# A change to a kernel

A Trainium2 kernel in Tile. Each change is traced through the code before it is run; then its result is given, and at the end why.

## The inputs

From the reference program:

~~~python
D_MODEL = 1024
BATCH = 1
SEQ = 256
DEPTH = 2
N_A_LAYERS = DEPTH // 2
N_B_LAYERS = DEPTH - N_A_LAYERS
D_FF = 2816
MOBA_HEADS = 16
MOBA_HEAD_DIM = D_MODEL // MOBA_HEADS
MOBA_BLOCK = 256
MOBA_TOPK = 3
MOBA_Q_CHUNK = 64
REL_BUCKETS = 32
REL_MAX_DIST = 128
MLA_HEADS = 16
MLA_Q_LORA = 384
MLA_KV_LORA = 256
MLA_NOPE = 64
MLA_ROPE = 32
MLA_V = 64
MLA_QK = MLA_NOPE + MLA_ROPE
ATTN_Q_BLOCK = 128
ROPE_BASE = 10000.0
EPS = 1e-6
NEG = -1e30
kernel_name = "yoco_moba_mla_macaron_adaln"
_drawn_inputs = setup_inputs
def setup_inputs(seed: int = 0) -> dict:
    key = jax.random.key(seed)
    ks = iter(jax.random.split(key, 32))
    D, F = D_MODEL, D_FF
    NA, NB = N_A_LAYERS, N_B_LAYERS
    def nrm(shape, fan_in, mult=1.0):
        return jax.random.normal(next(ks), shape, jnp.float32) * (mult * fan_in ** -0.5)
    def gain(shape):
        return 1.0 + 0.02 * jax.random.normal(next(ks), shape, jnp.float32)
    def small(shape, s=0.02):
        return s * jax.random.normal(next(ks), shape, jnp.float32)
    x = jax.random.normal(next(ks), (BATCH, SEQ, D), jnp.float32)
    c = jax.random.normal(next(ks), (BATCH, D), jnp.float32)
    offsets = jax.random.randint(next(ks), (BATCH,), 0, 1024, dtype=jnp.int32)
    positions = offsets[:, None] + jnp.arange(SEQ, dtype=jnp.int32)[None, :]
    return {
        "x": x,
        "c": c,
        "positions": positions,
        "ada_w": nrm((DEPTH, D, 9 * D), D, 0.5),
        "ada_b": small((DEPTH, 9 * D)),
        "norm_g": gain((DEPTH, 3, D)),
        "ffn_w_gate": nrm((DEPTH, 2, D, F), D),
        "ffn_w_up": nrm((DEPTH, 2, D, F), D),
        "ffn_w_down": nrm((DEPTH, 2, F, D), F),
        "rel_bias": small((REL_BUCKETS, MOBA_HEADS), 0.5),
        "moba_w_qkv": nrm((NA, D, 3 * MOBA_HEADS * MOBA_HEAD_DIM), D),
        "moba_q_g": gain((NA, MOBA_HEAD_DIM)),
        "moba_k_g": gain((NA, MOBA_HEAD_DIM)),
        "moba_w_o": nrm((NA, MOBA_HEADS * MOBA_HEAD_DIM, D), MOBA_HEADS * MOBA_HEAD_DIM),
        "kv_ada_w": nrm((D, 2 * D), D, 0.5),
        "kv_ada_b": small((2 * D,)),
        "kv_norm_g": gain((D,)),
        "w_dkv": nrm((D, MLA_KV_LORA + MLA_ROPE), D),
        "kv_a_norm_g": gain((MLA_KV_LORA,)),
        "w_uk": nrm((MLA_KV_LORA, MLA_HEADS * MLA_NOPE), MLA_KV_LORA),
        "w_uv": nrm((MLA_KV_LORA, MLA_HEADS * MLA_V), MLA_KV_LORA),
        "mla_k_g": gain((MLA_QK,)),
        "mla_w_dq": nrm((NB, D, MLA_Q_LORA), D),
        "mla_q_a_norm_g": gain((NB, MLA_Q_LORA)),
        "mla_w_uq": nrm((NB, MLA_Q_LORA, MLA_HEADS * MLA_QK), MLA_Q_LORA),
        "mla_q_g": gain((NB, MLA_QK)),
        "mla_w_o": nrm((NB, MLA_HEADS * MLA_V, D), MLA_HEADS * MLA_V),
    }
def setup_inputs(seed=0):
    import zlib
    import numpy as np
    out = dict(_drawn_inputs(seed))
    spreads = {}
    factors = {'ada_b': 2.707,
     'norm_g': 8.0,
     'moba_q_g': 8.0,
     'moba_k_g': 8.0,
     'kv_ada_b': 8.0,
     'kv_norm_g': 8.0,
     'kv_a_norm_g': 22.368,
     'mla_k_g': 23.12,
     'mla_q_a_norm_g': 8.0,
     'mla_q_g': 8.0}
    for name, (base, spread) in spreads.items():
        noise = np.random.default_rng([zlib.crc32(name.encode()), seed]).standard_normal(out[name].shape)
        drawn = base * np.exp(spread * noise) if base else spread * noise
        out[name] = __import__('jax').numpy.asarray(drawn.astype(out[name].dtype))
    for name, factor in factors.items():
        out[name] = (out[name] * factor).astype(out[name].dtype)
    return out
~~~

## The kernel

This version passes the check below. Parts that the changes do not touch are left out, as marked.

~~~python
import bisect
import heapq
import math
import random
from contextlib import ExitStack, contextmanager
import concourse.bass as bass
import concourse.tile as tile
from concourse import mybir
from concourse.masks import make_identity
from concourse._compat import with_exitstack
F32 = mybir.dt.float32
F32R = mybir.dt.float32r
BF16 = mybir.dt.bfloat16
I32 = mybir.dt.int32
AF = mybir.ActivationFunctionType
ALU = mybir.AluOpType
AX = mybir.AxisListType
PSUM = bass.MemoryType.PSUM
DRAM = bass.MemoryType.DRAM
P = 128
D = 1024
KD = D // P
S = 256
NT = S // P
F = 2816
KF = F // P
# ... lines 27 to 37 stand in the diff
FIRST_A = 1024
ADDING = 2.2
WHOLE = 2, 0, 0, 0, 0, 0, 0, 0
WARM = 9
FILL = 6
HALVES = 4
LAST = 3, 3, 3, 4.45
TURN = 5
H = 16
DH = 64
GH = 4
NG = H // GH
QL = 384
KVL = 256
RO = 32
HR = RO // 2
QK = 96
EPS = 1e-6
NEG = -1e30
NB = 32
# ... lines 58 to 85 left out
NK = KD * len(NORMS)
# ... lines 87 to 94 left out
def down_tiles(wd, steps, first, pairs, before):
    k, j = 0 if first else 2 * pairs, first + 2 * before
    for step in steps.split():
# ... lines 98 to 103 left out
def weight_tiles():
    for layer in range(2):
        for idx in range(2):
            wg, wu, wd = (("ffn_w_" + n, (layer, idx)) for n in ("gate", "up", "down"))
# ... lines 108 to 112 left out
            for f0 in range(FB if (layer, idx) != (0, 0) else B1 * P, F, S):
                for w in (wg, wu):
                    yield [(*w, f0)], 0, KD, min(S, F - f0)
                for _ in range(EARLY.get((layer, idx), {}).get(f0 // P + 2, 0)):
                    yield [(*wd, 0), (*wd, 512)], pair, 2, 512
                    pair += 2
            if (layer, idx) in STEPS:
                yield from down_tiles(wd, *[x[layer, idx] for x in (STEPS, PAIRED, PAIRS, BEFORE)])
# ... lines 121 to 146 left out
def lay_out(v):
    import numpy as np
    def tiled(w, kt):
        return w.reshape(kt, P, -1).transpose(1, 0, 2).reshape(-1)
    out = {"w": np.concatenate([
        tiled(np.concatenate([v[n][at][k0 * P:(k0 + kt) * P, c:c + cols] for n, at, c in parts], axis=1), kt)
        for parts, k0, kt, cols in weight_tiles()])}
    out["first"] = np.stack([v["ffn_w_" + n][0, 0, :, :B1 * P].reshape(KD, P, B1, P) for n in ("gate", "up")], axis=3)
    first = out["first"].reshape(KD, P, -1)
    out["first"] = np.concatenate([first[:, :, :FIRST_A].reshape(KD, -1), first[:, :, FIRST_A:].reshape(KD, -1)], axis=1)
    mats, cols, gates = [], np.zeros((P, 3, NK), np.float32), []
    for key, i in vectors():
# ... lines 159 to 166 left out
        else:
            c0 = NORMS.index(key) * KD
            cols[:, i, c0:c0 + KD] = b.reshape(KD, P).T
    gains = np.concatenate([v["norm_g"].reshape(6 * KD, P), v["kv_norm_g"].reshape(KD, P)])
    cols[:, 2] = gains.T
    c0 = NORMS.index((0, 0)) * KD
    out["near"] = np.concatenate([*[cols[:, i, c0:c0 + KD] for i in range(3)], v["c"].reshape(KD, P).T], axis=1)
# ... lines 174 to 180 left out
    out.update(ada=np.stack(mats), gates=np.concatenate(gates, axis=1), cols=np.concatenate([cols.reshape(P, -1), *more], axis=1))
# ... lines 182 to 187 left out
    return out
def bcast_row(ap, n, parts=P):
    return bass.AP(tensor=ap.tensor, offset=ap.offset, ap=[[0, parts], [1, n]])
WAKE = 100.0
BEGIN = {"PE": 740.0, "DVE": 820.0, "Activation": 740.0, "Pool": 740.0, "SP": 740.0}
FIRST_BYTE = 2300.0
PER_DMA = 50.0
SWITCH = 240.0
FROM_SHORT = 100.0
COLD = 4050.0
SETTLED = 14e3
FROM_NARROW = 5.2
TABLE = 1280.0
RATE = 330.0
FIRST_RATE = 409.5
FETCH = 19.0e3, 1250.0
FLIGHT = 8
HELD = 40e3
SOON = 600.0
# ... lines 207 to 212 stand in the diff
          (256.1, 4785), (286.18, 5435), (286.18, 5586), (286.18, 5792), (286.18, 5823), (286.18, 5869),
          (304.51, 6503), (297.63, 6565), (736.8, 25), (739.27, 45), (714.14, 80), (740.46, 105),
          (706.51, 216), (716.01, 233), (740.23, 326), (739.32, 470), (716.01, 613), (710.81, 652),
          (715.4, 690), (714.8, 974), (714.48, 1024), (739.4, 1111), (740.98, 1283), (714.48, 2144),
          (740.78, 2329), (768.3, 3678), (764.58, 3707), (780.82, 3771), (780.3, 3806), (691.62, 49179),
          (698.17, 95681), (706.04, 8876), (691.62, 8800), (691.62, 58621), (708.86, 51700), (704.47, 62287),
          (699.78, 50763), (712.42, 19487), (695.63, 22013), (715.14, 78796), (706.87, 57827),
          (709.7, 31537), (709.7, 59483), (709.46, 24293), (740.7, 68415), (740.37, 82308), (740.37, 94376),
          (743.3, 74160), (781.13, 61465), (811.88, 12545), (817.97, 81033), (818.88, 99701), (847.89, 5229),
          (848.2, 9745), (834.33, 10820), (846.71, 12792), (843.2, 16302), (849.45, 65274), (847.61, 74260),
          (843.84, 94964), (850.4, 40802), (843.74, 20747), (856.76, 78357), (847.55, 91862),
          (851.25, 94329), (841.89, 8946), (864.09, 27043), (873.33, 67171), (871.93, 67209),
          (923.47, 14765), (913.98, 46026), (908.15, 76061), (917.58, 7857), (931.73, 9518), (933.82, 81928),
          (916.28, 86272), (915.55, 99286), (919.2, 20280), (922.09, 95450), (919.94, 20364),
          (935.63, 39843), (930.65, 652), (934.33, 34680), (840.84, 36900), (708.86, 53708), (801.54, 3876),
          (830.26, 79151), (743.3, 30768), (709.71, 97589))
ENGINES = ("PE", "DVE", "Activation", "Pool", "SP")
def elements(ap):
    return math.prod(c for _, c in ap.ap[1:])
def duration(i, aps):
    kind, e = type(i).__name__, i.engine.name
    n = max([elements(x) for x in aps] or [0])
    if kind == "InstDMACopy":
        return (700.0 if e == "Pool" else 330.0), 0.0
    if e == "PE":
        if kind != "InstMatmult":
            return 12.0, 12.0
        cols, dt = elements(aps[-1]), i.ins[0].dtype
        if i.is_transpose:
            c = 109.0
        elif dt == F32R:
            c = max(256, cols) / 2.4 + 13.3
        elif dt == F32:
            c = 2 * max(112.0, cols / 1.2 + 2.5)
            if DH in (aps[-1].ap[0][1], aps[0].ap[0][1]):
                c /= 2
        else:
            c = max(29.3, cols / 2.4)
        return c, c + 165.0
    psum = any(x.tensor.space == PSUM for x in aps)
    if e == "DVE":
        if kind == "InstTensorScalarPtr":
            full = len([x for x in aps if elements(x) == n]) > 2
            d = 205.0 + (1.05 if full else 0.54) * n if n > 8 else 155.0
            if aps[-1].tensor.dtype == mybir.dt.bfloat16 and n > 8:
                d = 267.0 + 0.42 * n
            elif len(aps) > 3 and not full:
                d = 267.0 + 1.05 * n if n > 8 else d
        elif kind == "InstTensorCopy":
            d = 150.0 + (1.045 if psum else 0.53) * n
        elif kind == "InstMemset":
# ... lines 264 to 267 left out
    if e == "Activation":
        d = (165.0 if psum else 195.0) + 0.845 * n + 95.0 * (len(aps) - 2) + 15.0 * (len(i.outs) > 1)
        return (d - 110.0, d - 95.0) if len(aps) > 3 and len(i.outs) > 1 else (d - 110.0, d)
    if e == "Pool":
# ... lines 272 to 277 left out
class Order:
    def __init__(self, nc, tc, rank, held, late, anchor):
        self.tc, self.rank, self.held = tc, rank, held
        self.tiles = {t.name: t for t in tc.info.tiles}
        self.ins, self.pre, self.aps = [], [], []
        self.uses, self.opened, self.halves = {}, {}, 0
        closed, seen, masks = [], {}, {}
        for i in nc.cur_bb.bb.instructions:
            kind = type(i).__name__
            if kind == "BassTilePoolBoundary":
                if i.op == "release":
                    closed.append(i.bass_pool_name)
                else:
                    self.opened[i.bass_pool_name] = list(closed)
            elif kind != "InstRegisterMove":
                self.add(i, seen, masks)
        n = len(self.ins)
        sums = {}
        for k, (i, aps) in enumerate(zip(self.ins, self.aps)):
            if self.pe_mode(i, aps) == "short" and elements(aps[-1]) < P:
                sums.setdefault(aps[-1].tensor.name, []).append(k)
        for ks in sums.values():
            self.pre[ks[0]] = set().union(*[self.pre[k] for k in ks]).difference(ks)
        self.eng = [i.engine.name for i in self.ins]
        self.dma = [type(i).__name__ == "InstDMACopy" for i in self.ins]
# ... lines 303 to 308 stand in the diff
        self.npre = [len(p) for p in self.pre]
        for j, p in enumerate(self.pre):
            for i in p:
                self.succ[i].append(j)
        index = {i.name: k for k, i in enumerate(self.ins)}
        for x in late:
            if x in index:
                self.after[index[anchor]].append(index[x])
                self.npre[index[x]] += 1
        self.ring, self.bufs, self.rings, self.next_tile = {}, {}, {}, {}
        self.tiles_of = [[] for _ in range(n)]
        pools = {p.name: p for p in tc.info.pools}
        for name, us in self.uses.items():
            t = self.tiles[name]
            if t.space == DRAM:
                continue
            tag = str(t.tag).rsplit("_", 1)[0]
            pool = max((p for p in pools if tag.endswith("_" + p)), key=len)
            r = self.ring[name] = pool, tag
# ... lines 328 to 340 left out
    def add(self, i, seen, masks):
        me, pre, aps = len(self.ins), set(), []
        for out, xs in ((False, i.ins), (True, i.outs)):
            for ap in [x.bass_ap for x in xs if getattr(x, "bass_ap", None) is not None]:
                aps.append(ap)
                t = self.tiles.get(ap.tensor.name)
                if t is None:
                    continue
                if t.space == DRAM:
                    p0, m = ap.offset, 1
                    p1 = p0 + sum(abs(s) * (c - 1) for s, c in ap.ap) + 1
                elif t.space == PSUM:
# ... lines 353 to 367 left out
                for j, w, q0, q1, m2 in mine:
                    if (w or out or t.space == PSUM) and j != me and q0 < p1 and p0 < q1 and m & m2:
# ... lines 370 to 376 left out
        if i.engine.name == "PE":
            half = type(i).__name__ == "InstMatmult" and (DH in (aps[0].ap[0][1], aps[-1].ap[0][1]) or aps[1].ap[-1][0] == 0)
# ... lines 379 to 381 left out
        self.ins.append(i)
        self.pre.append(pre)
        self.aps.append(aps)
    def pe_mode(self, i, aps):
        if type(i).__name__ != "InstMatmult":
# ... lines 387 to 389 left out
        if i.ins[0].dtype == F32:
            return "half" if DH in (aps[-1].ap[0][1], aps[0].ap[0][1]) else "full"
        return "wide" if i.ins[0].dtype == F32R else "short"
    def transfer(self, k):
        a, o = self.aps[k][0], self.aps[k][-1]
        run = 4 * min(x.ap[-1][1] if x.ap[-1][0] == 1 else 1 for x in (a, o))
        eff = 1.0 if run >= 1024 else 0.93 if run >= 512 else 0.5 if run >= 128 else 0.03
        if self.eng[k] == "Pool" and o.tensor.name.startswith("lo"):
            eff /= ADDING
        return 4 * elements(o) * o.ap[0][1] / (RATE * eff)
    def needs(self, pe_time):
        need = [1e12] * len(self.ins)
        for k in range(len(self.ins) - 1, -1, -1):
            then = [need[s] for s in self.succ[k]]
            then += [need[self.uses[self.next_tile[t]][0]] for t in self.tiles_of[k] if t in self.next_tile]
            d = min(then) - WAKE if then else 1e12
            d -= 2200.0 + self.transfer(k) if self.dma[k] else self.cost[k][1]
            if self.eng[k] == "PE" and not (type(self.ins[k]).__name__ == "InstMatmult" and self.ins[k].is_transpose):
                d = min(d, pe_time[k])
            need[k] = min([d] + [need[s] - 1.0 for s in self.after[k]])
            if self.ins[k].name in self.rank:
                need[k] = min(need[k], 1e6 * self.rank[self.ins[k].name] - 1e8)
        return [float(k) if e == "PE" else x for k, (x, e) in enumerate(zip(need, self.eng))]
    def place(self, need, until=1e15):
        n = len(self.ins)
        left, ready, start, done = list(self.npre), [0.0] * n, [1e15] * n, [0.0] * n
        free, order = dict(BEGIN), {e: [] for e in ENGINES}
        known, avail = {e: [] for e in ENGINES}, {e: [] for e in ENGINES}
        slots = {r: [0.0] * b for r, b in self.bufs.items()}
        at = dict.fromkeys(self.rings, 0)
        users = {t: len(self.uses[t]) for t in self.ring}
        last_use, granted, waiting, asked = {}, {}, {}, {}
# ... lines 422 to 427 stand in the diff
            old = [p for p in self.opened[r[0]] if p in in_pool]
            while slots[r] and at[r] < len(l) and l[at[r]] in asked and not any(in_pool[p] for p in old):
                t = l[at[r]]
                at[r] += 1
                s = min(slots[r])
                slots[r].remove(s)
                granted[t] = max([s] + [pool_end.get(p, 0.0) for p in old])
                got.append(t)
            for t in got:
                for k in waiting.pop(t, ()):
                    consider(k)
        def consider(k):
            r = ready[k]
            for t in self.tiles_of[k]:
                if t not in granted:
                    waiting.setdefault(t, []).append(k)
                    if t not in asked:
                        asked[t] = True
                        grant(self.ring[t])
                    return
                r = max(r, granted[t] + (WAKE if granted[t] else 0.0))
            r = ready[k] = max(r, self.held.get(self.ins[k].name, 0.0))
            heapq.heappush(known[self.eng[k]], (r, k))
        def choose(e, t):
            av = avail[e]
            if e == "PE":
# ... lines 454 to 456 left out
                if x is not first and first[2] <= t and order[e] and order[e][-1] in self.pre[first[1]]:
# ... lines 458 to 460 left out
            for r, j in known[e]:
                if r < t + min(self.cost[x[1]][0], SOON) and need[j] < x[0] - 500.0:
                    fit = [y for y in av if t + self.cost[y[1]][0] <= r + 60.0]
                    if fit:
                        return min(fit)
                    if need[j] < t + 3000.0:
                        free[e] = r
# ... lines 468 to 474 left out
        while placed < n:
            t, e = 1e15, None
            for x in ENGINES:
                if x == "SP" and len(flight) >= FLIGHT:
                    free[x] = max(free[x], flight[-FLIGHT] + 50.0)
                if avail[x] or known[x]:
                    s = free[x] if avail[x] else max(free[x], known[x][0][0])
# ... lines 482 to 486 left out
            while known[e] and known[e][0][0] <= t:
                r, k = heapq.heappop(known[e])
                avail[e].append((need[k], k, r))
            x = choose(e, t)
            if x is None:
                continue
            avail[e].remove(x)
            k = x[1]
            occ, dur = self.cost[k]
            if self.table[k] and self.table[k] != table:
                table = self.table[k]
                d = max(0.0, TABLE - (t - idle_from))
                occ, dur = occ + d, dur + d
            if e == "PE" and type(self.ins[k]).__name__ == "InstMatmult":
                now, d = self.mode[k], 0.0
                if now != mode and "half" in (now, mode):
                    d = SWITCH
                elif mode == "short" != now:
                    d = FROM_SHORT
                if now == "wide":
                    wide = -5 if occ < 130.0 else wide + 1
                    if -5 < wide <= 0:
                        d += FROM_NARROW
                if t < COLD:
                    occ, dur = 2 * occ, dur + occ
# ... lines 512 to 518 stand in the diff
                    lock = max(free["DVE"], t) + self.cost[min(at_once)[1]][0]
                d = lock - t - 150.0
                occ, dur = occ + max(d, 0.0), dur + max(d, 0.0)
            if self.dma[k]:
                was = dma_free
                dma_free = max(dma_free, t + 1700.0 if t > FIRST_BYTE else 0.0) + (self.transfer(k) * RATE / FIRST_RATE + PER_DMA if t < HELD else self.transfer(k))
                if was <= FETCH[0] < dma_free:
                    dma_free += FETCH[1]
                dur = dma_free + 800.0 - t
                if e != "Pool":
                    flight.append(t + dur)
            start[k], done[k] = t, t + dur
            free[e] = t + occ
            if e == "Activation":
                idle_from = free[e]
            order[e].append(k)
            placed += 1
            for s in self.succ[k]:
                if self.eng[s] != e or self.dma[k]:
                    r = done[k] + WAKE
                else:
                    r = t + occ if e == "PE" else done[k] + 35.0
# ... lines 541 to 548 left out
            for u in self.tiles_of[k]:
                users[u] -= 1
                last_use[u] = max(last_use.get(u, 0.0), done[k])
                r = self.ring[u]
                in_pool[r[0]] -= 1
                pool_end[r[0]] = max(pool_end.get(r[0], 0.0), done[k])
# ... lines 555 to 561 left out
        self.start, self.done = start, done
        return order, max(done)
    def trial(self, at, seed, best, need):
# ... lines 565 to 567 left out
        if kind < 0.65:
            return [x + rnd.gauss(0, by) if e != "PE" and at - back <= t < at + 300.0 and rnd.random() < few else x
                    for x, t, e in zip(need, start, self.eng)]
        new, sums = list(need), {}
        for k in pe:
            if max(at - back, SETTLED) <= start[k] < at + back:
                t = self.aps[k][-1].tensor.name
# ... lines 575 to 578 left out
    def work_out(self):
        t, pe_time, best = 0.0, [0.0] * len(self.ins), None
        for k, e in enumerate(self.eng):
            if e == "PE":
                pe_time[k] = t
                t += self.cost[k][0]
        for _ in range(ROUND_OF_ORDER):
            need = self.needs(pe_time)
            order, end = self.place(need)
            best, kept = (end, order, self.start, self.done), need
            pe_time = self.start
        for at, seed in TRIALS:
            kept = self.trial(1e3 * at, seed, best, kept)
            order, end = self.place(kept)
            best = end, order, self.start, self.done
        self.best, self.kept = best, kept
        return best
    def apply(self):
        info = mybir.DependencyInfo(mybir.DependencyClass.NoSync, mybir.DependencyReason.DATA)
        for ks in self.work_out()[1].values():
            for a, b in zip(ks, ks[1:]):
                self.tc.add_manual_dep(self.ins[b], self.ins[a].name, info, reason="order")
@with_exitstack
def trunk(ctx: ExitStack, tc: tile.TileContext, a: dict, out: bass.AP):
# ... lines 603 to 605 left out
    splitp = ctx.enter_context(tc.tile_pool(name="splitp", bufs=8))
# ... lines 607 to 609 left out
    tp = ctx.enter_context(tc.tile_pool(name="tp", bufs=2))
    sp = ctx.enter_context(tc.tile_pool(name="sp", bufs=8))
    dp = ctx.enter_context(tc.tile_pool(name="dp", bufs=1, space=DRAM))
    ps_mm = ctx.enter_context(tc.tile_pool(name="ps_mm", bufs=4, space=PSUM))
    ps_tr = ctx.enter_context(tc.tile_pool(name="ps_tr", bufs=4, space=PSUM))
# ... lines 615 to 655 left out
            yield
        for n in names:
            first_rank.setdefault(n, j)
    ident = cp.tile([P, P], F32, name="ident")
    make_identity(nc, ident)
    mhalf = cp.tile([P, 8], F32, name="mhalf")
    nc.vector.memset(mhalf, -0.5)
    xs = [cp.tile([P, D], F32, name=f"x{t}") for t in range(NT)]
    pos_f = a["positions"].rearrange("o s -> (o s)")
    all_cols = cp.tile([P, 3 * NK + NT + 4 + 2 * RO], F32, name="cols")
    near_c = cp.tile([P, 4 * KD], F32, name="near")
    near = near_c.rearrange("p (i k) -> p i k", i=4)
    places = {}
    c0 = 3 * NK
    for name, n in (("pos", NT), ("moba_q", 1), ("moba_k", 1), ("q", 1), ("q_pe", RO), ("k", 1), ("k_pe", RO)):
        places[name] = all_cols[:, c0:c0 + n]
        c0 += n
    cols = all_cols[:, :3 * NK].rearrange("p (i c) -> p i c", i=3)
    m_cols = cp.tile([P, 2, NK], F32, name="m_cols")
# ... lines 675 to 687 stand in the diff
    def col_slice(i, key, k0=0, n=KD):
        c0 = NORMS.index(key) * KD + k0
        if i == 2 and key == (0, 0):
            return near[:, 2, k0:k0 + n]
        return (m_cols if i < 2 else cols)[:, i, c0:c0 + n]
    def column(key, i, k, wt):
        c = NORMS.index(key) * KD + k
        b = near[:, i, k:k + 1] if key == (0, 0) else cols[:, i, c:c + 1]
        nc.vector.tensor_tensor_reduce(wt, wt, c_b, 1.0, b, op0=ALU.mult, op1=ALU.add,
                                       accum_out=m_cols[:, i, c:c + 1])
    def scale_col(key, k0=0, n=KD):
        s = col_slice(1, key, k0, n)
        nc.vector.scalar_tensor_tensor(s, s, 1.0, col_slice(2, key, k0, n), op0=ALU.add, op1=ALU.mult)
    mods = {}
    ready = set()
    def mod(*key):
        until(lambda: key in ready)
        return mods.get(key)
    def ada_tile(j, k):
# ... lines 707 to 718 left out
    def ada_gate(j, key, row):
# ... lines 720 to 732 left out
        t = mods[key, "g"] = modp.tile([P, D], F32, tag="gate", name=nm("gate"))
# ... lines 734 to 736 left out
    def ada_stream():
        row = 0
        for j, (key, i) in enumerate(vectors()):
# ... lines 740 to 742 left out
            elif key != (0, 0):
# ... lines 744 to 758 left out
    def seven(raw):
        b = raw.rearrange("p (k h c) -> p k h c", k=2, h=2)
        t13, t24 = [adap.tile([P, 1024], F32, tag="adaw", name=nm(x)) for x in ("t13", "t24")]
        b11 = split(raw[:, :512], 512)
        b2 = split(raw[:, 1024:], 1024)
        nc.vector.tensor_tensor(t13.rearrange("p (k c) -> p k c", k=2), b[:, :, 1, :],
                                raw[:, :1024].rearrange("p (k c) -> p k c", k=2), op=ALU.subtract)
        h13 = split(t13, 1024)
        nc.vector.tensor_tensor(t24[:, :512], t13[:, 512:], raw[:, :512], op=ALU.add)
        nc.vector.tensor_tensor(t24[:, 512:], raw[:, 1024:1536], t24[:, :512], op=ALU.subtract)
        h24 = split(t24, 1024)
        b21, b22 = [[x[:, i * 512:(i + 1) * 512] for x in b2] for i in range(2)]
        t1, t3 = [[x[:, i * 512:(i + 1) * 512] for x in h13] for i in range(2)]
        t2, t4 = [[x[:, i * 512:(i + 1) * 512] for x in h24] for i in range(2)]
        return [b11, b21, b22, t4, t1, t2, t3]
    wsrc = weight_tiles()
    wq, wpos, kept_raw = [], [0], []
    def wload():
        parts, k0, kt, cols = next(wsrc)
        cols *= len(parts)
        whole = parts[0][0] == "w_dkv"
        if whole:
            raw = splitp.tile([P, kt * cols], F32, tag=("hi", "lo")[k0 // 3 % 2], name=nm("whole"))
# ... lines 782 to 788 stand in the diff
        if kt == 2 and len(parts) == 2 and cols == 1024:
            return seven(raw)
        kept_raw[:] = kept_raw[-1:] + [(raw, k0)]
        per = max(1, 1024 // cols)
# ... lines 793 to 799 stand in the diff
    n_tiles = [sum(1 for _ in weight_tiles())]
    def ahead(n):
        while len(wq) < n and n_tiles[0]:
            n_tiles[0] -= 1
            wq.append(wload())
    def nextw(look=LOOK):
        ahead(look + 1)
        return wq.pop(0)
    def mm3(ps, lh, ll, rh, rl, start, stop):
        nc.tensor.matmul(ps, lh, rh, start=start, stop=False)
        nc.tensor.matmul(ps, lh, rl, start=False, stop=False)
        nc.tensor.matmul(ps, ll, rh, start=False, stop=stop)
        pe(3 * max(256, rh.shape[-1]) * 0.422e-3)
    def mm_tile():
        return ps_mm.tile([P, 512], F32, tag="mm", name=nm("mm"))
    def tr_tile():
        return ps_tr.tile([P, 512], F32, tag="tr", name=nm("tr"))
    def at_tile():
        return ps_tr.tile([P, 512], F32, tag="tr", name=nm("at"))
    def split_evac(hi, lo, ps):
        nc.scalar.activation(hi, ps, AF.Copy)
        return nc.vector.tensor_tensor(lo, ps, hi.bitcast(F32), op=ALU.subtract)
# ... lines 822 to 841 left out
    def modulate_cols(t, r, keys, c0, n, wait):
        y = tp.tile([P, n], F32, tag="y", name=nm("y"), bufs=4)
        nc.scalar.activation(y, xs[t][:, c0:c0 + n], AF.Copy, scale=r)
        def fin():
# ... lines 846 to 849 left out
            for i, (key, h) in enumerate(keys):
                if h[1] is None:
# ... lines 852 to 862 left out
    def modulate(xT, z, key, k0, n, on_vector=False):
# ... lines 864 to 870 left out
    def split_h(h, c0, n, z):
        ks = slice(c0 // P, (c0 + n) // P)
# ... lines 873 to 897 left out
    def resid(t, half, ps, gate, last=False, part=slice(0, 512), done=512, plus=None):
        cs = slice(half * 512 + part.start, half * 512 + part.stop)
        y = tp.tile([P, 512], F32, tag="ry", name=nm("ry"), bufs=1)[:, part]
        if plus is not None:
            nc.vector.tensor_tensor(plus, ps, plus, op=ALU.add)
            ps = plus
        nc.vector.tensor_tensor(y, ps, gate[:, cs], op=ALU.mult)
        nc.vector.tensor_tensor(xs[t][:, cs], xs[t][:, cs], y, op=ALU.add)
        if last:
            cs = slice(cs.start, min(cs.start + done, cs.stop))
            nc.sync.dma_start(out[0, t * P:(t + 1) * P, cs], xs[t][:, cs])
        if not last:
            stat(t, half, y)
# ... lines 911 to 914 left out
    def ffn(layer, idx, h, after, ada_to, start=None):
        last = (layer, idx) == (1, 1)
        pairs = PAIRS.get((layer, idx), 0)
        early = EARLY.get((layer, idx), {})
        with ExitStack() as st:
# ... lines 920 to 922 left out
            def units(f, gate, up=None):
                g = gp.tile([P, S], F32, tag="gT", name=nm("g"), bufs=2)
                if up is None:
                    gate, up = gate[:, :S], gate[:, S:]
                    nc.scalar.activation(g, gate, AF.Silu)
                else:
                    u = gp.tile([P, S], F32, tag="uT", name=nm("u"), bufs=1 if start else 2)
                    for x, ps in ((g, gate), (u, up)):
# ... lines 931 to 947 left out
            strassen = {"at": (layer, idx), "pool": gp, "j": 0}
            def left_sums(f, g1, g2):
# ... lines 950 to 956 left out
                if not early and j == 0:
                    parts = [tp.tile([P, 256], F32R, tag="y", name=nm("sums"), bufs=4) for _ in range(4)]
                    for i in range(2):
                        split_evac(parts[i], parts[i + 2], s[:, i * 256:(i + 1) * 256])
                    sums[j] = [(kslice(parts[i // 2], i % 2), kslice(parts[i // 2 + 2], i % 2)) for i in range(4)]
# ... lines 962 to 969 left out
            ada_pace(ada_to, 90.0 if last else FFN_PACE, 40.0 if start else 0.0)
            accs = {t: [] for t in range(NT)}
            parts = [[], []]
            for t in range(0 if start else NT):
                for i, pl in enumerate(parts):
                    ps = mm_tile()
                    for k in range(KD):
# ... lines 977 to 979 left out
                        if last and not last_ffn:
# ... lines 981 to 1003 left out
            for f0 in range(B1 * P if start else FB, F, S):
# ... lines 1005 to 1011 left out
                parts = [[], []]
# ... lines 1013 to 1016 left out
                for f, low in [(f, low) for low in range(2) for f in fs] if both else [(f, low) for f in fs for low in range(2)]:
                    if f not in ps:
                        ps[f] = [(tr_tile if early else mm_tile)() for _ in range(2)]
                    for i, pl in enumerate(parts):
# ... lines 1021 to 1043 left out
            for half in range(2):
# ... lines 1045 to 1056 left out
                gate = mod((layer, 2 * idx), "g")
                resid(0, half, acc[0], gate)
# ... lines 1059 to 1063 left out
                resid(1, half, acc[1], gate)
            after(1)
    def pair_step(strassen, gT, sums, a, z):
        j = strassen["j"]
        strassen["j"] += 1
        k = PAIRED[strassen["at"]] + 2 * j
# ... lines 1070 to 1078 left out
        brief = BEFORE[strassen["at"]] > j
        def add(at, x, w):
            started = at in acc
            if not started:
                acc[at] = mm_tile()
            mm3(acc[at], *x, *w, start=not started, stop=False)
# ... lines 1085 to 1101 left out
    def seven_down(strassen, gT, sums, after, ada_to):
        halves = lo, hi = slice(0, 512), slice(512, 1024)
        at = strassen["at"]
        acc, pairs = strassen.setdefault("acc", {}), PAIRS[at]
        def rows(ts, half, k0, wl, stop=None):
# ... lines 1107 to 1113 left out
        first = PAIRED[at]
        end = KF if first + 2 * pairs < KF else first
        first_tail = end - TAIL
        k0 = 0 if first else 2 * pairs
# ... lines 1118 to 1122 left out
        def step_of(step):
# ... lines 1124 to 1129 left out
            pair_step(strassen, gT, sums, j == BEFORE[at], j == pairs - 1)
        steps = STEPS[at].split()
        while strassen["j"] < pairs:
            step_of(steps.pop(0))
        gate = mod((at[0], 2 * at[1]), "g")
        def base(t, half, y):
            x = xs[t][:, halves[half]]
            nc.vector.tensor_tensor(y, y, gate[:, halves[half]], op=ALU.mult)
# ... lines 1138 to 1140 left out
        if BEFORE[at]:
# ... lines 1142 to 1145 left out
        else:
            p1, p5, p6, p7 = strassen["shared"]
            u, v = [adap.tile([P, 1024], F32, tag="adaw", name=nm("u")) for _ in range(2)]
            nc.scalar.activation(u[:, lo], p1, AF.Copy)
            plus(u[:, hi], p6, u[:, lo])
            plus(v[:, lo], p7, u[:, hi])
            plus(v[:, hi], p5, u[:, hi])
        if at == (1, 1):
            base(1, 1, p5)
            rest = {(0, 0): p1, (1, 0): p7, (0, 1): p6}
        else:
            base(0, 0, u[:, lo])
            base(0, 1, v[:, hi])
            nc.vector.tensor_tensor(u[:, hi], p5, v[:, lo], op=ALU.add)
            base(1, 0, v[:, lo])
            base(1, 1, u[:, hi])
# ... lines 1162 to 1167 left out
            for t in range(NT):
                for half in range(2):
                    for k, wl in chunks:
                        rows([t], half, k, wl[half], end - 1)
                    resid(t, half, acc[t, half], gate)
# ... lines 1173 to 1177 left out
            return
        for step in steps[:-1]:
            step_of(step)
        wl = nextw()
        for t in range(NT):
            rows([t], 0, first_tail, wl, end - 1)
            resid(t, 0, acc[t, 0], gate, True, plus=rest[t, 0])
        wl = nextw()
        rows([0], 1, first_tail, wl, end - 1)
        resid(0, 1, acc[0, 1], gate, True, plus=rest[0, 1])
        more = tr_tile()[:, :256]
        scaled = adap.tile([P, TAIL * 256], F32, tag="adaw", name=nm("scaled"))
        cs = slice(768, 1024)
        raw = kept_raw[-1][0]
        nc.vector.tensor_tensor(scaled.rearrange("p (k c) -> p k c", k=TAIL), raw.rearrange("p (k c) -> p k c", k=TAIL)[:, :, 256:],
                                gate[:, None, cs].to_broadcast([P, TAIL, 256]), op=ALU.mult)
        ends = split(scaled, TAIL * 256)
        begun = (1, 1) in acc
        last = acc[1, 1] if begun else mm_tile()
        for j, w in enumerate(wl):
            mm3(last[:, :256], *gT[first_tail + j, 1], *[x[:, :256] for x in w], start=j == 0 and not begun, stop=j == TAIL - 1)
        for j in range(TAIL):
            mm3(more, *gT[first_tail + j, 1], *[x[:, j * 256:(j + 1) * 256] for x in ends], start=j == 0, stop=j == TAIL - 1)
        resid(1, 1, last, gate, True, done=256)
        nc.vector.tensor_tensor(xs[1][:, cs], more, xs[1][:, cs], op=ALU.add)
        nc.scalar.dma_start(out[0, P:, cs], xs[1][:, cs])
        after(1)
    def attention(ap, g, qTs, kTs, vs, bias, oT, state, after_s=None, halves=True):
        pT, ss, sms = {}, [], []
        UNITS = [(0, [0, 1, 2, 3]), (1, [0, 2] if halves else [0, 1]), (1, [1, 3] if halves else [2, 3])]
        def scores():
            until(lambda: "late" in state or state.get("av", 0) >= g // 2 * 2)
            state.pop("late", lambda: None)()
            banks = []
            for t, es in UNITS:
                nk = P * (t + 1)
                ps = at_tile()
                ps3 = ps.rearrange("p (e k) -> p e k", k=nk)
                if halves:
                    odd = mm_tile()[:, :2 * P].rearrange("p (e k) -> p e k", k=P) if t == 0 else None
                    banks.append([(odd if odd is not None and e % 2 else ps3)[:, e // 2, :] for e in es])
                    continue
                banks.append([ps3[:, i, :] for i in range(len(es))])
                for i, e in enumerate(es):
                    nc.tensor.matmul(ps3[:, i, :], qTs(e, t), kTs(e, nk), start=True, stop=True)
            for t in range(NT if halves else 0):
# ... lines 1224 to 1229 left out
            for (t, es), ps3 in zip(UNITS, banks):
# ... lines 1231 to 1276 left out
        def values():
            pos = [at_tile().rearrange("p (r t q) -> p r t q", r=GH // 2, t=NT) for _ in range(2)]
            for po, (_, vs_, pT_) in zip(pos, state["avs"]):
# ... lines 1280 to 1287 left out
            for po, (g_, _, _) in zip(pos, state.pop("avs")):
# ... lines 1289 to 1296 left out
    def out_proj(oT, gate_key, after):
# ... lines 1298 to 1301 left out
        for t, half, k0 in ((0, 0, 0), (0, 1, 0), (1, 0, 0), (0, 0, 4), (0, 1, 4), (1, 1, 0), (1, 0, 4), (1, 1, 4)):
# ... lines 1303 to 1306 left out
            if k0:
                resid(t, half, acc[t, half], mod(gate_key, "g"))
                if half:
                    after(t)
    def head_rstd(ap, src, n, d, extra=None):
        sq = ap.tile([P, 512], F32, tag="sq", name=nm("sq"), bufs=1)[:, :n]
        nc.scalar.activation(sq, src, AF.Square, scale=d ** -0.5)
        nh = n // (d if extra is None else DH)
        v, v2, r = [small([P, 2 * GH], g)[:, :nh] for g in ("hv", "hv2", "hr")]
        nc.vector.tensor_reduce(v, sq.rearrange("p (h d) -> p h d", h=nh), axis=AX.X, op=ALU.add)
        nc.vector.tensor_scalar(v2, v, EPS if extra is None else extra, None, op0=ALU.add)
# ... lines 1318 to 1321 left out
    def bias_steps():
        V = nc.vector
        with ExitStack() as st:
# ... lines 1325 to 1349 left out
            def parts():
# ... lines 1351 to 1363 left out
            groups.append(parts)
# ... lines 1365 to 1406 left out
    def moba(h, after):
        with ExitStack() as st:
            ap = st.enter_context(tc.tile_pool(name="moba", bufs=1))
            bg = {}
            def load_bias(g):
                bg[g] = ap.tile([P, 3, P // NB, GH * NB], F32, tag="bg", name=nm("bg"))
                cs = slice(g * GH * NB, (g + 1) * GH * NB)
# ... lines 1414 to 1419 left out
            state, parts, qn, v = {}, {}, {}, {}
            def wt(nme, k):
                pl = parts.setdefault(nme, [])
# ... lines 1423 to 1448 left out
            def rows(e):
                return slice(e % 2 * DH, (e % 2 + 1) * DH)
# ... lines 1451 to 1526 left out
    def rope_apply(ap, dst, src, shape, CG, SG):
# ... lines 1528 to 1531 left out
        nc.vector.tensor_tensor(m1, src, CG, op=ALU.mult)
        nc.vector.tensor_tensor(m2, src, SG, op=ALU.mult)
        nc.vector.tensor_tensor(dst[..., :HR], m1[..., :HR], m2[..., HR:], op=ALU.subtract)
        nc.vector.tensor_tensor(dst[..., HR:], m1[..., HR:], m2[..., :HR], op=ALU.add)
    def lat_norm_T(ap, src, n, gain, lat, t):
        y = ap.tile([P, 512], F32, tag="w", name=nm("ly"), bufs=3)[:, :n]
        s = small([P, 1], "ssq0")
        nc.scalar.activation(y, src, AF.Square, scale=n ** -0.5, accum_out=s)
# ... lines 1540 to 1542 left out
        nc.vector.scalar_tensor_tensor(y, src, r, gain, op0=ALU.mult, op1=ALU.mult)
# ... lines 1544 to 1552 left out
    def mla(h, hs, after):
        with ExitStack() as st:
# ... lines 1555 to 1566 left out
            for t in range(NT):
                for i, (src, n) in ((1, (h, QL)), (0, (hs, NV))):
                    ps = mm_tile()
                    for k in range(KD):
                        if len(pls[i]) <= k:
                            pls[i] += nextw()
                        if i:
                            mm3(ps[:, :n], *hk(src[t], k), *pls[i][k], start=k == 0, stop=k == KD - 1)
                            continue
                        until(lambda: k in src[t][2])
                        nc.tensor.matmul(ps[:, :n], src[t][0][:, k * P:(k + 1) * P], pls[i][k], start=k == 0, stop=k == KD - 1)
# ... lines 1578 to 1594 left out
            def proj(t, src, pl_, nk, n):
                until(lambda: t in src[2])
                ps = mm_tile()
                for k in range(nk):
                    mm3(ps[:, :n], src[0][:, k, t * P:(t + 1) * P],
                        src[1][:, k, t * P:(t + 1) * P], *pl_[k],
# ... lines 1601 to 1650 left out
    def first(units):
        key = (0, 0)
        n1 = 2 * B1 * P
        with ExitStack() as st:
            fp = st.enter_context(tc.tile_pool(name="fp", bufs=1))
# ... lines 1656 to 1663 left out
            wt = [[splitp.tile([P, D], F32, tag=g, name=nm("adaw")) for g in ("hi", "lo")] for _ in range(KD)]
            cuts = (0, FIRST_A, n1)
            raws = [rawp.tile([P, 2048], F32, tag="raw", name=nm("raw")) for _ in range(3)]
            raws += [adap.tile([P, D], F32, tag="adaw", name=nm("raw")) for _ in range(3)]
            place = [(r[:, :FIRST_A], r[:, FIRST_A:n1]) for r in raws[:3]]
            place += [(r, fp.tile([P, n1 - FIRST_A], F32, name=nm("raw"))) for r in raws[3:]]
            place += place[3:5]
            def load_w(k):
                for w, c, e in zip(place[k], cuts, cuts[1:]):
                    src = a["first"][k, c * P:e * P].rearrange("(p f) -> p f", p=P)
                    step = (e - c) // 2 if k < 4 else e - c
                    for c1 in range(0, e - c, step):
                        with ranked(2 * k + (LAST[2 * (c > 0) + (c1 > 0)] if k < 4 else 3)):
                            nc.sync.dma_start(w[:, c1:c1 + step], src[:, c1:c1 + step])
            with ranked(0):
                nc.scalar.dma_start(near_c, a["near"])
            hold(lambda: nc.sync.dma_start(all_cols, a["cols"]))
# ... lines 1681 to 1744 left out
            for k in range(KD):
                with ranked(2 * k + 2):
# ... lines 1747 to 1753 left out
                    else:
                        part = small([P, 1], "var")
                        for c1, was, now in ((0, near[:, 0, k:k + 1], part), (D // 2, part, m_cols[:, 0, k:k + 1])):
# ... lines 1757 to 1763 left out
                    hi, lo = [fp.tile([P, n1], F32R, tag=g, name=nm(g), bufs=2) for g in ("whi", "wlo")]
                    pieces = []
                    for w, c, e in zip(place[k], cuts, cuts[1:]):
                        step = (e - c) // 2 if k < 4 else e - c
                        pieces += [(slice(c1, c1 + step), w[:, c1 - c:c1 - c + step]) for c1 in range(c, e, step)]
                    c0 = WHOLE[k] * 2 * P
                    pieces = [(slice(max(cs.start, c0), cs.stop), src[:, max(0, c0 - cs.start):]) for cs, src in pieces if cs.stop > c0]
                    if k == 0:
                        nc.scalar.activation(hi[:, pieces[0][0]], pieces[0][1], AF.Copy)
# ... lines 1773 to 1775 left out
                with ranked(2 * k + 3):
                    for j, (cs, src) in enumerate(pieces):
                        when = 2 * k + (LAST[j - len(pieces)] if k < 4 else 3)
                        with ranked(when):
                            if k or j:
                                nc.scalar.activation(hi[:, cs], src, AF.Copy)
                        with ranked(when):
                            nc.vector.tensor_tensor(lo[:, cs], src, hi.bitcast(F32)[:, cs], op=ALU.subtract)
# ... lines 1784 to 1788 left out
                for f in range(B1):
                    if f == TURN and (k == 0 or k % 2 and k + 1 < KD):
                        xT.update((j, transposed(j)) for j in range(k + 1, k + 2 + k % 2))
                    if f < WHOLE[k]:
                        for i in range(2):
                            nc.tensor.matmul(accs[f][:, i * S:(i + 1) * S], place[k][0][:, (2 * f + i) * P:(2 * f + i + 1) * P], z,
                                             start=i == k == 0, stop=i == 1 and k == KD - 1)
                        continue
                    todo = [(i, w, x) for i in range(2) for w, x in ((hi, hh), (hi, hl), (lo, hh))]
                    if k == 0:
                        todo = [(i, w, x) for w, x in ((hi, hh), (lo, hh), (hi, hl)) for i in range(2)]
# ... lines 1800 to 1828 left out
def kernel(**inputs):
# ... lines 1830 to 1833 left out
    arrays, aps = {}, {}
    for name, v in lay_out(inputs).items():
        v = np.ascontiguousarray(v)
        arrays[f"in_{name}_dram"] = v
        aps[name] = nc.dram_tensor(f"in_{name}_dram", v.shape, mybir.dt.from_np(v.dtype),
                                   kind="ExternalInput").ap()
    out = nc.dram_tensor("out_0_dram", (1, S, D), F32, kind="ExternalOutput").ap()
    with tile.TileContext(nc) as tc:
        trunk(tc, aps, out)
    r = run_bass_kernel_spmd(nc, [arrays], core_ids=[0])
    return r.results[0]["out_0_dram"]
~~~

## The check

Each version is built for the chip and then run in the instruction-level simulator with its race detector on. The run must end, and the outputs must be finite and agree with the reference within bounds. A version can fail by a data race, a semaphore race, a deadlock, NaN or inf, wrong values, a read of memory that it has not written, or a refusal by the build. The simulator fills memory that was never written with NaN and refuses most reads of bytes that still belong to an earlier tile. Tile gives a tile its slot at its first write; tiles of one tag take their slots in the order in which the code first writes them, while other ready work may be reordered; a deadlock over slots is found when the kernel is built.

## Change 1, to the kernel above

~~~diff
--- before.py
+++ after.py
@@ -27,11 +27,11 @@
 FB = 512
 TAIL = 4
 B1 = 7
-STEPS = {(1, 0): "4 p p 4 4 2 4", (1, 1): "2 4"}
+STEPS = {(1, 0): "4 p p 4 4 2 4", (1, 1): "4"}
 PAIRED = {(1, 0): 12, (1, 1): 0}
-EARLY = {(1, 1): {6: 2, 10: 2, 14: 2, 18: 2}}
+EARLY = {(1, 1): {6: 2, 10: 2, 14: 2, 18: 2, 20: 1}}
 SLOTS = 10
-DMA_AT = [("gate", f) for f in range(8, 22, 4)]
+DMA_AT = [("gate", f) for f in range(4, 22, 2)]
 BEFORE = {key: sum(EARLY.get(key, {}).values()) for key in STEPS}
 PAIRS = {key: steps.count("p") + BEFORE[key] for key, steps in STEPS.items()}
 BY_DMA = [("ffn_w_" + n, (1, 1), f * P) for n, f in DMA_AT]
@@ -207,6 +207,7 @@
 MARGIN = 400.0
 ROUND_OF_ORDER = 2
 PORT = 250.0
+GRIP = 50.0, 725.0, 577.0, 160.0
 TRIALS = ((22.03, 5), (28.53, 74), (28.53, 181), (22.87, 220), (27.57, 328), (27.57, 471), (34.83, 1096),
           (27.57, 1146), (34.83, 1166), (34.09, 1219), (28.32, 1242), (77.25, 1896), (73.85, 2210),
           (76.12, 2335), (73.61, 2357), (71.99, 2487), (76.66, 2524), (211.8, 3769), (256.1, 4752),
@@ -303,6 +304,9 @@
         self.cost = [duration(i, a) for i, a in zip(self.ins, self.aps)]
         self.mode = [self.pe_mode(i, a) for i, a in zip(self.ins, self.aps)]
         self.two = [type(i).__name__ in ("InstTensorTensor", "InstCustomDveAnt") for i in self.ins]
+        self.grips = [type(i).__name__ == "InstTensorScalarAffineSelect" for i in self.ins]
+        self.port = [e == "DVE" and all(x.tensor.space not in (PSUM, DRAM) for x in a) and max(elements(x) for x in a) > 8
+                     for e, a in zip(self.eng, self.aps)]
         self.table = [{"Silu": "s", "Sin": "s", "Exp": "e"}.get(str(getattr(i, "func", "")).rsplit(".", 1)[-1])
                       if e == "Activation" else None for i, e in zip(self.ins, self.eng)]
         self.succ, self.after = [[] for _ in range(n)], [[] for _ in range(n)]
@@ -422,6 +426,7 @@
         in_pool, pool_end = {}, {}
         for t, r in self.ring.items():
             in_pool[r[0]] = in_pool.get(r[0], 0) + users[t]
+        gripped, porting = (0.0, 0.0), 0.0
         flight, dma_free, mode, table, idle_from, wide, paired = [], FIRST_BYTE, None, None, 0.0, 0, 0.0
         def grant(r):
             l, got = self.rings[r], []
@@ -512,7 +517,20 @@
                 occ, dur, mode = occ + d, dur + d, now
             if e == "DVE" and self.two[k]:
                 paired = t + occ
-            if e == "Pool" and not self.dma[k]:
+            if e == "DVE" and self.port[k]:
+                d = max(0.0, gripped[1] - t) if t >= gripped[0] else 0.0
+                occ, dur = occ + d, dur + d
+                porting = t + occ
+            if e == "Pool" and self.grips[k]:
+                soon = [x[:2] for x in avail["DVE"]] + [(need[j], j) for r, j in known["DVE"] if r < t + GRIP[0]]
+                lock = since = max(porting, t)
+                if soon and free["DVE"] < t + GRIP[0] and self.port[min(soon)[1]]:
+                    lock = max(free["DVE"], t) + self.cost[min(soon)[1]][0]
+                    since = lock - 20.0
+                dur = max(GRIP[1], lock - t + GRIP[2])
+                occ = dur - 70.0
+                gripped = since, t + dur - GRIP[3]
+            elif e == "Pool" and not self.dma[k]:
                 at_once = [x for x in avail["DVE"]] + [(need[j], j) for r, j in known["DVE"] if r < t + PORT]
                 lock = paired
                 if at_once and free["DVE"] < t + PORT and self.two[min(at_once)[1]]:
@@ -675,13 +693,13 @@
     g_cols = cp.tile([P, 6 * KD], F32, name="g_cols")
     gate_d = [dp.tile([D], F32, name=f"gate_d{i}") for i in range(6)]
     c_b = cp.tile([P, D], F32, name="c_b")
-    def split(src, n, by_dma=False):
+    def split(src, n, again=None):
         hi = splitp.tile([P, n], F32R, tag="hi", name=nm("hi"))
         lo = splitp.tile([P, n], F32R, tag="lo", name=nm("lo"))
         nc.scalar.activation(hi, src, AF.Copy)
-        if by_dma:
+        if again is not None:
             nc.scalar.activation(lo, src, AF.Copy, scale=-1.0)
-            nc.gpsimd.dma_start(lo.bitcast(F32), src, accum_op=ALU.add)
+            nc.gpsimd.dma_start(lo, again.bitcast(F32R), accum_op=ALU.add)
             return hi, lo
         nc.vector.tensor_tensor(lo, src, hi.bitcast(F32), op=ALU.subtract)
         return hi, lo
@@ -782,7 +800,8 @@
         else:
             raw = rawp.tile([P, kt * cols], F32, tag="raw", name=nm("raw"))
         n = P * kt * cols
-        nc.sync.dma_start(raw, a["w"][wpos[0]:wpos[0] + n].rearrange("(p f) -> p f", p=P))
+        place = a["w"][wpos[0]:wpos[0] + n].rearrange("(p f) -> p f", p=P)
+        nc.sync.dma_start(raw, place)
         wpos[0] += n
         if whole:
             return [raw[:, j * cols:(j + 1) * cols] for j in range(kt)]
@@ -793,7 +812,8 @@
         pairs = []
         for k0 in range(0, kt, per):
             n = min(per, kt - k0)
-            hi, lo = split(raw[:, k0 * cols:(k0 + n) * cols], n * cols, parts[0] in BY_DMA and k0 >= kt // 2)
+            at = slice(k0 * cols, (k0 + n) * cols)
+            hi, lo = split(raw[:, at], n * cols, place[:, at] if parts[0] in BY_DMA and k0 >= kt // 2 else None)
             for j in range(n):
                 pairs.append((hi[:, j * cols:(j + 1) * cols], lo[:, j * cols:(j + 1) * cols]))
         return pairs
~~~

### Trace

1. The diff, hunk by hunk.
 - Constants: `STEPS[(1, 1)]` goes from "2 4" to "4"; `EARLY[(1, 1)]` gains `20: 1`; `DMA_AT` goes from f = 8, 12, 16, 20 to 4, 6, ..., 20. `BEFORE`, `PAIRS` and `BY_DMA` follow from these.
 - `GRIP`: one new tuple of four numbers.
 - `Order.__init__`: new lists `self.grips` and `self.port`.
 - `place`: new locals `gripped` and `porting`, a DVE branch and a Pool branch. Only modelled times change.
 - `split`: the flag becomes `again`, an access pattern; the accumulating DMA reads DRAM instead of `src` and writes `lo` as F32R. Tag "lo" of `splitp`.
 - `wload`: `place` names the DRAM slice, and `split` receives `place[:, at]`.

2. Derived counts. `BEFORE[(1, 1)]` is 2+2+2+2+1 = 9. "4" holds no "p", so `PAIRS[(1, 1)]` is 9, formerly 8. Nine pairs cover rows 0..17 of KF = 22. In `seven_down`, `first = PAIRED[at]` is 0, `end = KF if first + 2 * pairs < KF` gives 18 < 22, so end = 22, and `first_tail = end - TAIL` is 18. Before, 16 rows went to pairs, 16 and 17 to step "2", and 18..21 to the tail. All 22 rows are still covered once. On the load side `k, j = 0 if first else 2 * pairs, ...` starts at k = 18, so its "4" step begins at row 18. Lines 98 to 103 are left out, but start and step agree with the consumer.

3. Does the new early tile get emitted at a place where it is consumed? In `weight_tiles` the key is `f0 // P + 2`, with f0 = 512, 768, ..., 2560, giving 6, 8, ..., 22. Key 20 is met at f0 = 2304, after the gate and up tiles there. It yields one tile of rows `pair` = 16 and 17: kt = 2, two parts, 1024 columns in all, so `if kt == 2 and len(parts) == 2 and cols == 1024` takes it to `seven`, like the earlier eight. The ffn side is left out at the point of use. `early = EARLY.get((layer, idx), {})` reads the same table.

4. Are rows 16 and 17 of the activations ready when pair 8 is taken? At f0 = 2304 units 18 and 19 are in progress, and units 16 and 17 belong to the previous step. `k = PAIRED[...] + 2 * j` with j = 8 gives 16. For comparison, key 6 takes pairs 0 and 1 with units 0..5 reached, and key 18 takes pairs 6 and 7 with 0..17 reached. Pair 8 at key 20 keeps the same or greater distance. If sums are kept per pair until used, the most outstanding is three, at keys 6, 10, 14 and 18 alike. The new pair is number 8, which at key 18 occupies the place that pair 2 had at key 6. The storage lines 962 to 969 are left out; the printed schedule shows no larger backlog.

5. What goes with the removed "2" step? Formerly `for step in steps[:-1]: step_of(step)` ran once, over rows 16 and 17. Now `steps[:-1]` is empty, so a tail accumulator may be new. Would a matmul then accumulate onto an unopened bank? For (1, 1), `begun = (1, 1) in acc` becomes false if nothing else opened it, and then `last = acc[1, 1] if begun else mm_tile()` allocates and `start=j == 0 and not begun` sets the start flag on row 18. The Trainium skill's PSUM page says that the first matmul of a group has to clear the written bits, and this does so. `more` opens with `start=j == 0` unchanged. The other three pass through `rows`, whose body (1107 to 1113) is left out. `step_of`, which handled the former "2", is left out too, so whether `rows` opened those accumulators there cannot be seen. `rows([t], 0, first_tail, wl, end - 1)` carries the same stop row, 21. No printed line requires an earlier opening.

6. PSUM slots in the tail. Four "mm" and four "tr" banks exist. In the tail the new form finishes the four accumulators one after another: (0,0), (1,0), (0,1), (1,1). Each is read by `resid`, which ends its use. Demand does not grow. `rest` and `base(1, 1, p5)` still read the pair results, which now contain rows 16 and 17 by pair 8. The closing flag for the last pair comes with the early call, which is in left-out lines, and every `mm3` in `add` has stop=False anyway.

7. Does `kept_raw[-1]` still hold the tail? `seven` returns before `kept_raw` is set. The last loaded tile is the right half of the tail, of 4 rows by 512 columns, and `raw.rearrange("p (k c) -> p k c", k=TAIL)[:, :, 256:]` fits it. The order of tiles at the end is unchanged.

8. `BY_DMA` matching. Gate tiles carry `parts[0] = ("ffn_w_gate", (1, 1), f0)`, with f0/128 = 4, 6, ..., 20, so all nine match. Columns are min(256, 2816 - f0) = 256 even at f0 = 2560; kt = 8, per = 4. k0 = 0 gives `again` None; k0 = 4 gives at = slice(1024, 2048), n * cols = 1024. Up tiles do not match.

9. Does the second read fetch the same bytes? `place` is formed from `wpos[0]` before `wpos[0] += n`, and the same object feeds `nc.sync.dma_start(raw, place)`. `place[:, 1024:2048]` has 128 rows of 1024 at pitch 2048, exactly the raw half that ScalarE reads. The array is an external input, and no printed line writes it.

10. Legality of `nc.gpsimd.dma_start(lo, again.bitcast(F32R), accum_op=ALU.add)`. The Trainium skill's DMA page gives accumulating and casting DMAs to the GpSimd queue, and states that a float32r source is read as float32 while a float32r destination casts. So the unrounded weight is added to -hi, and only the sum is rounded. If the source were rounded first, the sum would be zero and the low half lost; that page's wording closes this. The rounded remainder is what the VectorE path also writes to an F32R `lo`. Sizes match: 4 bytes each way, so bitcast keeps the shape. The page does not say whether cast and accumulate combine; both belong to the same queue, and no printed rule forbids the pair.

11. Ordering of the accumulate. The same page warns that an accumulate reads its destination and writes later, so neighbours on those bytes must wait. ScalarE writes all of `lo` with scale -1.0; the DMA names the same tile `lo`; matmuls then read slices of it. Each is a tracked access on one tile, so Tile places a semaphore between them. Each destination element is named once. Dropping the read of `raw` is safe, since the DMA no longer uses it and the slot may be freed without waiting for that DMA.

12. Scheduler code. `x[:2]` of `avail` is (need, k), and the `known` entries are rebuilt as (need[j], j), so `min(soon)[1]` is an index. `lock` and `since` are always set; `gripped` starts as (0.0, 0.0), giving d = 0. `max(elements(x) for x in a)` would fail on a DVE instruction without operands; every printed VectorE call has at least an output. `transfer` sees `o` as `lo`, with name prefix "lo", and runs of 4096 bytes. Orders come from `place`, which respects `pre` and slot grants, so a new order stays a feasible one.

13. Weighing. Row counts, tile streams, start flags and DRAM slices all agree. The riskiest new access is the accumulating DMA from DRAM into F32R `lo`; it is closed by the GpSimd issue, the same `place` slice and the float32 reading of its source. What remains is the unprinted bodies of `rows` and the sums, and a builder rule on accumulate with F32R. The forecast is a pass.

Verdict before the run: it passes the check (chance of passing: 78 in 100).

### Result

The version read memory that it had not written, or went out of bounds.

~~~text
RuntimeError: Attempt to read data for psum tensor mm_2315_10753 (id: 388) accessed memory that's potentially conflicting with
  - mm_1946_9084 (line 834, id: 326)
~~~

## Trying a fix

The message reports a read of PSUM tile `mm_2315_10753` on bytes still held by the earlier `mm_1946_9084`; line 834, the latter's, is `mm_tile`'s return. By recount, `STEPS[(1, 1)]` at "4" leaves `steps[:-1]` empty, so likely no `rows` opens `acc[1, 1]`. `begun` is then false and `last` is a fresh tile. Its matmuls write `last[:, :256]` only, four rows of weights, while `resid(1, 1, last, gate, True, done=256)` multiplies all 512 columns; `done` narrows only the output DMA. The removed step "2" likely filled columns 256 to 511. The repair must limit the residual to 256 columns when `begun` is false: `more` already supplies the rest. Zeroing the other half would cost an extra PSUM write. The other printed tail calls go through `rows` on full halves.

~~~diff
--- before.py
+++ after.py
@@ -1219,5 +1219,6 @@
         for j in range(TAIL):
             mm3(more, *gT[first_tail + j, 1], *[x[:, j * 256:(j + 1) * 256] for x in ends], start=j == 0, stop=j == TAIL - 1)
-        resid(1, 1, last, gate, True, done=256)
+        part = slice(0, 512 if begun else 256)
+        resid(1, 1, last[:, part], gate, True, part=part, done=256)
         nc.vector.tensor_tensor(xs[1][:, cs], more, xs[1][:, cs], op=ALU.add)
         nc.scalar.dma_start(out[0, P:, cs], xs[1][:, cs])
~~~

With `begun` false, `resid` reads only the written 256 columns, updates columns 512 to 767 of `xs[1]` and sends those. Columns 768 to 1023 already hold `base(1, 1, p5)` and receive `more` before their own DMA. Operand widths agree at 256, and no tile or slot is added. The failing tile lies at the tail, so most earlier work has likely run. Values, including the accumulating DMA, and the changed placement remain the risk. Chance of passing: 88 in 100.

The patched version passed the check.

The run confirms that the narrowed `resid` call ends the refused read and that the values stay within bounds, though the patched version was not run on a chip. The patch cures the fault and gives up nothing of change 1: no order is added. With `begun` true the patch would leave the call as it was, so the pass shows that `begun` was false: nothing had opened `acc[1, 1]`. What the removed step "2" wrote, and "on full halves", rest on left-out lines. The accumulating DMA from DRAM was not tested alone.

## Why change 1 failed

The check's rule decides: the simulator refuses most reads of bytes that still belong to an earlier tile, and it refused this one. A matmul with the start flag makes valid only the columns that it writes, and a reader must stay within the columns that have been written in its tile. Before the change, step "2" likely opened this accumulator at full width, which protected the full-width `resid`.

On a chip the stale products reach only `xs[1]` columns 768 to 1023. Without `plus`, the old call stored columns 512 to 767 (`done=256`), but the next line adds `more` to the polluted columns and they are then stored. The output would be wrong: harm (not run).

The trace in hindsight. Step 5 went wrong. It saw `begun` become false and `last` become a new tile, but asked only about the start flag: "this does so". It assumed that opening the group made the whole tile valid. The writer `mm3(last[:, :256], ...)` and the reader `resid(1, 1, last, ...)`, whose default is `part=slice(0, 512)`, were both printed.

Step 5 also said that no printed line requires an earlier opening; that call does. Step 6 counted banks and passed over the same `resid` call. Step 13 then put the remaining risk in the accumulating DMA and in unprinted bodies, while the mismatch of widths stood in printed lines.

Steps 8 to 11, on the accumulating DMA, are borne out in so far as the patched version keeps it and passes the check.

To carry over. When a change empties the steps that open an accumulator, check that the remaining matmuls together write every column its reader takes, default slices included; a correct start flag covers only the columns written.
